# A change to a kernel

A Trainium2 kernel in Tile. Each change is traced through the code before it is run; then its result is given, and at the end why.

## The inputs

From the reference program:

~~~python
D_MODEL = 1024
BATCH = 1
SEQ = 256
DEPTH = 2
DEC_BATCH = 8
DEC_SEQ = 8
PAST_LEN = 1024
PAGE_SIZE = 128
SSM_GROUP = 16
SSM_GROUPS = D_MODEL // SSM_GROUP
SSM_STATE = 64
DT_MIN = 1e-3
DT_MAX = 1e-1
MLA_HEADS = 8
QK_NOPE = 128
QK_ROPE = 64
V_HEAD = 128
KV_LORA = 256
Q_LORA = 384
ROPE_BASE = 10000.0
Q_BLOCK = 128
MLA_SCALE = (QK_NOPE + QK_ROPE) ** -0.5
MEM_TOKENS = 256
MEM_HEADS = 4
MEM_HEAD_DIM = D_MODEL // MEM_HEADS
MEM_SCALE = MEM_HEAD_DIM ** -0.5
D_FF = 4 * D_MODEL
EPS = 1e-6
kernel_name = 'yoco_s5_mla_memory_decoder_step'
~~~

## The kernel

This version passes the check below. Parts that the changes do not touch are left out, as marked.

~~~python
from contextlib import ExitStack
import numpy as np
import concourse.bass as bass
import concourse.bacc as bacc
import concourse.tile as tile
from concourse import mybir
from concourse.bass_utils import run_bass_kernel_spmd
F32 = mybir.dt.float32
F32R = mybir.dt.float32r
I32 = mybir.dt.int32
AF = mybir.ActivationFunctionType
ALU = mybir.AluOpType
AX = mybir.AxisListType
PSUM = bass.MemoryType.PSUM
D = 1024
KD = D // 128
SEQ = 256
DB = 8
DS = 8
NT = SEQ + DB * DS
NS = DB * DS
PAST = 1024
PAGE = 128
NPG = PAST // PAGE
G, N, K = 64, 64, 16
L = DS
NC_P = SEQ // L
NCH = NC_P + DB
# ... lines 29 to 32 left out
MT = 256
MH = 4
FF = 4096
# ... lines 36 to 70 left out
def sub_ap(ap, offset, dims):
    return bass.AP(tensor=ap.tensor, offset=ap.offset + offset, ap=[list(ap.ap[0])] + [list(d) for d in dims])
class Trunk:
    def __init__(self, tc, I, O):
        self.tc, self.nc, self.I, self.O = tc, tc.nc, I, O
        self.mark = lambda name: None
# ... lines 77 to 80 left out
    def transpose(self, out, in_):
        b = in_.base_partition() if hasattr(in_, 'base_partition') else 0
        k = in_.shape[0]
        self.nc.tensor.transpose(out, in_, self.ident[b:b + k, b:b + k])
# ... lines 85 to 101 left out
        ps = self.ps_tp.tile([128, 512], F32, name="ss", tag="tp")
# ... lines 103 to 106 left out
    def rsqrt(self, ss, dim, extra=None, tag="r"):
        nc = self.nc
        n = ss.shape[1]
        rt = self.sm.tile([128, n], F32, name="rt", tag="rt" + tag, bufs=1)
        if extra is None:
            nc.scalar.activation(rt, ss, AF.Sqrt, bias=self.eps, scale=1.0 / dim)
        else:
            v = self.sm.tile([128, n], F32, name="rv", tag="rt" + tag, bufs=1)
            nc.vector.scalar_tensor_tensor(v, ss, 1.0 / dim, extra, op0=ALU.mult, op1=ALU.add)
            rt = self.sm.tile([128, n], F32, name="rt2", tag="rw", bufs=1)
# ... lines 117 to 122 left out
        raw = self.wp.tile([128, 1024], F32, name="wraw", bufs=self.WB[0])
        for shaper, src in srcs:
            nc.sync.dma_start(shaper(raw), src)
        hi = self.wp.tile([128, 1024], F32R, name="whi", bufs=self.WB[1])
# ... lines 127 to 131 left out
        nc.tensor.matmul(ps, wh, xh, start=start, stop=False)
        nc.tensor.matmul(ps, wh, xl, start=False, stop=False)
        nc.tensor.matmul(ps, wl, xh, start=False, stop=stop)
    def dense(self, W, KT, nb, xh, xl, evac, Gs, n=NT, pairs=None):
        Wv = W.rearrange("(k p) c -> p k c", p=128)
        b0 = 0
        gi = 0
        while b0 < nb:
# ... lines 140 to 143 left out
            for k0 in range(0, KT, kc):
# ... lines 145 to 148 left out
                else:
                    hw = w // 2
                    c0 = b0 // 2 * 128
# ... lines 152 to 162 left out
    def update(self, y, r, gpost, pres, stat=True):
        nc, h = self.nc, self.h
        st = self.stat_new()
        for j in range(KD):
# ... lines 167 to 169 left out
            for g, hi, lo in pres:
                nc.scalar.activation(hi[:, j, :], h[:, j, :], AF.Copy, scale=g(j))
                nc.vector.scalar_tensor_tensor(lo[:, j, :], h[:, j, :], g(j), hi[:, j, :].bitcast(F32),
                                               op0=ALU.mult, op1=ALU.subtract)
            if stat:
                self.stat_add(st, h[:, j, :])
        return st
    def gain(self, name, layer):
        base = (GAINS.index(name) * 2 + layer) * KD
        return lambda j: self.gT[:, base + j:base + j + 1]
    def xbuf(self):
        xh = self.xp.tile([128, KD, NT], F32R, name="xh")
        xl = self.xp.tile([128, KD, NT], F32R, name="xl")
        return xh, xl
    def build(self):
        tc, nc, I, O = self.tc, self.nc, self.I, self.O
        with ExitStack() as ctx:
            pool = lambda name, bufs=1, **k: ctx.enter_context(tc.tile_pool(name=name, bufs=bufs, **k))
            self.cp = pool("const")
            self.hp = pool("resid")
            self.sm = pool("small")
            self.wp = pool("weights")
            self.xp = pool("x")
# ... lines 193 to 199 stand in the diff
            self.ones = cp.tile([128, 128], F32, name="ones")
            nc.vector.memset(self.ones, 1.0)
            self.eps = cp.tile([128, 1], F32, name="eps")
# ... lines 203 to 210 left out
            ps = self.ps_tp.tile([128, 512], F32, name="gps", tag="tp")
            self.transpose(ps[:, :125], gn)
            nc.vector.tensor_copy(self.gT[:, :125], ps[:, :125])
            self.h = self.hp.tile([128, KD, NT], F32, name="h")
# ... lines 215 to 228 stand in the diff
    def load_x(self):
        nc, I, h = self.nc, self.I, self.h
        xt = []
        for i in range(3):
            t = self.wp.tile([128, 1024], F32, name="wraw", bufs=self.WB[0])
# ... lines 234 to 237 left out
            xt.append(t)
        st = self.stat_new()
        for j in range(KD):
            ps = self.ps_tp.tile([128, 512], F32, name="xps", tag="tp")
# ... lines 242 to 244 left out
            nc.vector.tensor_copy(h[:, j, :], ps[:, :NT])
            self.stat_add(st, h[:, j, :])
        self.r_x, _ = self.rsqrt(self.stat_sum(st), D)
    def store_y(self):
        nc, O, h = self.nc, self.O, self.h
        for i in range(3):
            n = 128 if i < 2 else NS
            t = self.wp.tile([128, 1024], F32, name="wraw", bufs=self.WB[0])
            for q in range(2):
                ps = self.ps_tp.tile([128, 512], F32, name="yps", tag="tp")
# ... lines 255 to 258 left out
                else:
                    nc.scalar.activation(t[:n, q * 512:(q + 1) * 512], ps[:n, :], AF.Copy)
            if i < 2:
# ... lines 262 to 269 stand in the diff
            nc.sync.dma_start(t, I['mem_prompt'][0, i * 128:(i + 1) * 128, :])
            mt.append(t)
        st = self.stat_new(MT)
        for j in range(KD):
            ps = self.ps_tp.tile([128, 512], F32, name="mps", tag="tp")
            for i in range(2):
                self.transpose(ps[:, i * 128:(i + 1) * 128], mt[i][:, j * 128:(j + 1) * 128])
            m = ps[:, :MT]
            nc.scalar.activation(xh[:, j, :MT], m, AF.Copy, scale=g(j))
            nc.vector.scalar_tensor_tensor(xl[:, j, :MT], m, g(j), xh[:, j, :MT].bitcast(F32),
                                           op0=ALU.mult, op1=ALU.subtract)
            self.stat_add(st, m)
        self.r_mem = mp.tile([128, MT], F32, name="r_mem")
        rt = mp.tile([128, MT], F32, name="rt_mem")
        nc.scalar.activation(rt, self.stat_sum(st), AF.Sqrt, bias=self.eps, scale=1.0 / D)
        nc.vector.reciprocal(self.r_mem, rt)
        self.r_memc = mp.tile([128, 2], F32, name="r_memc")
        ps = self.ps_tp.tile([128, 512], F32, name="mps2", tag="tp")
# ... lines 288 to 300 stand in the diff
        Wv = I['w_mem_v'][l].rearrange("(k p) c -> p k c", p=128)
        for half in range(2):
            pv = [self.ps_mm.tile([128, 512], F32, name="mm", tag="mm") for _ in range(2)]
            for k0 in range(0, KD, 2):
                hi, lo = self.load_chunk([(lambda t: t.rearrange("p (k c) -> p k c", c=512),
                                           Wv[:, k0:k0 + 2, half * 512:(half + 1) * 512])], 1024)
                for kk in range(2):
                    k = k0 + kk
                    s = slice(kk * 512, (kk + 1) * 512)
# ... lines 310 to 318 stand in the diff
                ps = self.ps_tp.tile([128, 512], F32, name="kps", tag="tp")
                for j in range(4):
# ... lines 321 to 327 stand in the diff
        eng.tensor_sub(outr, t1, t2)
# ... lines 329 to 342 stand in the diff
        with tc.tile_pool(name="ybuf", bufs=1) as yp:
            y = yp.tile([128, KD, NT], F32, name="y")
            st = self.stat_new()
            z1 = {}
            def evac(b, ps):
                grp, o = divmod(b, 4)
                if o < 2:
                    z1[o] = ps
                else:
                    j = grp * 2 + o - 2
                    sg = self.small("t_up", bufs=2)
                    nc.scalar.activation(sg, ps, AF.Sigmoid)
                    nc.vector.tensor_mul(y[:, j, :], z1[o - 2], sg)
                    self.stat_add(st, y[:, j, :])
            self.dense(I['w_glu'][0], KD, 2 * KD, lambda k: xh[:, k, :], lambda k: xl[:, k, :], evac, [4], pairs=D)
            r, _ = self.rsqrt(self.stat_sum(st), D)
            self.x = self.xbuf()
# ... lines 360 to 394 stand in the diff
        V.tensor_mul(w(3), ar, dt)
        A.activation(mag, w(3), AF.Exp)
        V.tensor_mul(ang, ai, dt)
        V.tensor_scalar(w(4), ang, 1.0 / (2 * np.pi), MAGIC, op0=ALU.mult, op1=ALU.add)
        V.tensor_scalar(w(4), w(4), MAGIC, None, op0=ALU.subtract)
        V.scalar_tensor_tensor(w(5), w(4), -C1, ang, op0=ALU.mult, op1=ALU.add)
        V.scalar_tensor_tensor(w(5), w(4), -C2, w(5), op0=ALU.mult, op1=ALU.add)
        V.scalar_tensor_tensor(w(5), w(4), -C3, w(5), op0=ALU.mult, op1=ALU.add)
        V.tensor_scalar(w(5), w(5), PI_IN, -PI_IN, op0=ALU.min, op1=ALU.max)
        A.activation(w(6), w(5), AF.Sin)
# ... lines 405 to 462 stand in the diff
        nc.sync.dma_start(gxn, I['norm_mix_pre'][0].rearrange("(g k) -> g k", k=K))
        V.tensor_copy(gx, gxn[:, None, :].to_broadcast([G, 8, K]))
        ps = tp("gups")
        self.transpose(ps[:, :G], gx.rearrange("g s k -> g (s k)"))
        V.tensor_copy(gU, ps[:, :G])
        dn = sp.tile([4, 4, 4, 32], F32, name="dn")
        V.memset(dn, 0.0)
        for hq in range(4):
            for q in range(4):
                g0 = (q // 2) * 32 + hq * 8 + (q % 2) * 4
                nc.sync.dma_start(dn[:, hq, q, 0:K], I['ssm_d'][0, g0 * K:(g0 + 4) * K].rearrange("(j k) -> j k", k=K))
        ps = tp("dps")
        for hq in range(4):
            self.transpose(ps[:, hq * 4:(hq + 1) * 4], dn[:, hq].rearrange("j q k -> j (q k)"))
        dT = sp.tile([128, 4, 4], F32, name="dT")
        V.tensor_copy(dT, ps[:, :16].rearrange("p (a b) -> p a b", a=4))
        dg = sp.tile([128, K], F32, name="dg")
        V.tensor_add(dg, self.ident[:, 0:K], self.ident[:, 32:32 + K])
        V.tensor_add(dg, dg, self.ident[:, 64:64 + K])
        V.tensor_add(dg, dg, self.ident[:, 96:96 + K])
        ps = tp("rps")
        for t in range(L):
# ... lines 485 to 502 stand in the diff
                for gl in range(8):
                    self.transpose(ps[:, gl * NCH:(gl + 1) * NCH], xr[:, gl].rearrange("p s k -> p (s k)"))
                g0 = hh * 32 + hq * 8
# ... lines 506 to 648 stand in the diff
                for s in range(L):
                    self.transpose(ps[:, s * NCH:(s + 1) * NCH],
                                   yc[hh * 64:hh * 64 + NCH, s].rearrange("c g k -> c (g k)"))
                j = hh * 4 + hq
                gt = self.small("t_up", bufs=2)
# ... lines 654 to 659 stand in the diff
        nc.vector.tensor_reduce(mx, ps, op=ALU.max, axis=AX.X)
        nc.vector.tensor_scalar(mx, mx, -scale, None, op0=ALU.mult)
        e = pool.tile([128, n], F32, name="e", bufs=3)
        s = pool.tile([128, 1], F32, name="s", bufs=4)
        nc.scalar.activation(e, ps, AF.Exp, bias=mx, scale=scale, accum_out=s)
        rs = pool.tile([128, 1], F32, name="rs", bufs=4)
        nc.vector.reciprocal(rs, s)
# ... lines 667 to 673 stand in the diff
        at = lambda name: self.ps_at.tile([128, 512], F32, name=name, tag="at")
        xh, xl = self.x
        r = self.r_next
# ... lines 677 to 682 stand in the diff
                V.tensor_mul(q[:, b, :], ps[:, :SEQ], r[:, :SEQ])
                V.tensor_mul(sub_ap(qm, b * 256, [[128, 2], [40, 4], [1, 8]]),
                             ps[:, SEQ:].rearrange("p (j i t) -> p j i t", j=2, i=4),
                             r[:, SEQ:].rearrange("p (j i t) -> p j i t", j=2, i=4))
            self.dense(I['w_mem_q'][l], KD, KD, lambda k: xh[:, k, :], lambda k: xl[:, k, :], evac, [4, 2])
            oh, ol = self.xbuf()
            self.mark(f'mas{l}')
            for j in range(2):
                sps = at("sps")
                vb = []
                for i in range(4):
                    b = 4 * j + i
                    kn = ap.tile([128, 2, D], F32, name="kn", bufs=2)
                    nc.sync.dma_start(kn, I['cache_mem_k'][l, b].rearrange("(i p) h d -> p i (h d)", p=128))
                    vv = ap.tile([128, 2, D], F32, name="vn", bufs=4)
                    nc.sync.dma_start(vv, I['cache_mem_v'][l, b].rearrange("(i p) h d -> p i (h d)", p=128))
                    vb.append(vv)
                    ktb = ap.tile([128, KD, MT], F32, name="ktb", bufs=2)
                    for b2 in range(4):
# ... lines 702 to 706 left out
                        dst = ktb[:, b2 * 2:b2 * 2 + 2, :].rearrange("p x m -> p (x m)")
# ... lines 708 to 739 left out
                src = ps[:, :256].rearrange("p (d h c) -> p h d c", d=2, h=4)
# ... lines 741 to 744 left out
            self.mark(f'map{l}')
            for h in range(MH):
                pt = ap.tile([128, 2, SEQ], F32, name="ptp", bufs=2)
                for qt in range(2):
                    sps = at("pps")
                    for db in range(2):
                        nc.tensor.matmul(sps[:, :MT], q[:, h * 2 + db, qt * 128:(qt + 1) * 128], kt[:, h * 2 + db, :],
                                         start=db == 0, stop=db == 1)
                    e, _ = self.softmax(ap, sps[:, :MT], MT, MEM_SCALE)
                    ps = tp("ptq")
                    for m in range(2):
                        self.transpose(ps[:, m * 128:(m + 1) * 128], e[:, m * 128:(m + 1) * 128])
                    A.activation(pt[:, :, qt * 128:(qt + 1) * 128], ps[:, :256].rearrange("p (m c) -> p m c", m=2), AF.Copy)
                for db in range(2):
# ... lines 759 to 761 left out
                                         start=m == 0, stop=m == 1)
                    b = h * 2 + db
# ... lines 764 to 770 stand in the diff
        nc = self.nc
        st = self.stat_new()
        def evac(b, ps):
            nc.scalar.activation(y[:, b, :], ps, AF.Copy)
            self.stat_add(st, ps)
        fh = oh if callable(oh) else (lambda k: oh[:, k, :])
        fl = ol if callable(ol) else (lambda k: ol[:, k, :])
        self.dense(W, KT, KD, fh, fl, evac, [2])
        self.mark('upd')
        r, _ = self.rsqrt(self.stat_sum(st), D, extra=extra)
        pres = []
        if pre is not None:
            self.x = self.xbuf()
            pres = [(self.gain(pre, l),) + tuple(self.x)]
        st = self.update(y, r, self.gain(post, l), pres, stat=not last)
        if not last:
            self.r_next, self.rt_next = self.rsqrt(self.stat_sum(st), D)
    def mlp(self, l):
        tc, nc, I = self.tc, self.nc, self.I
        V, A = nc.vector, nc.scalar
        xh, xl = self.x
        with tc.tile_pool(name="mlp", bufs=1) as hp:
# ... lines 793 to 797 left out
            hh = hp.tile([128, FF // 128, NT], F32R, name="hh")
# ... lines 799 to 811 left out
    def mla(self):
        tc, nc, I, O = self.tc, self.nc, self.I, self.O
        V, A = nc.vector, nc.scalar
        tp = lambda name: self.ps_tp.tile([128, 512], F32, name=name, tag="tp")
        at = lambda name: self.ps_at.tile([128, 512], F32, name=name, tag="at")
        h = self.h
        r, rt = self.r_next, self.rt_next
        with ExitStack() as ctx:
            pool = lambda name, bufs=1, **k: ctx.enter_context(tc.tile_pool(name=name, bufs=bufs, **k))
            mp = pool("mla")
# ... lines 822 to 836 left out
            with tc.tile_pool(name="mla1", bufs=1) as m1:
# ... lines 838 to 851 left out
                xh, xl = self.xbuf()
# ... lines 853 to 861 left out
                st = self.stat_new()
# ... lines 863 to 895 left out
                xh, xl = self.xbuf()
# ... lines 897 to 904 left out
                def evac_q(b, ps):
                    gq = self.gT[:, 122 + b:123 + b]
# ... lines 907 to 914 left out
                    t = self.wp.tile([128, 1024], F32, name="wraw", bufs=self.WB[0])
# ... lines 916 to 924 left out
                for hp in range(4):
                    c0 = hp * 384
# ... lines 927 to 953 left out
            with tc.tile_pool(name="mla2", bufs=1) as m2:
# ... lines 955 to 975 left out
                for hp in range(4):
                    for rb in range(2):
                        ps = at("pv")
                        pv = ps.rearrange("p (h q) -> p h q", h=2)
                        rc = slice(rb * 128, (rb + 1) * 128)
                        hs = slice(hp * 2, hp * 2 + 2)
# ... lines 982 to 986 left out
            with tc.tile_pool(name="mla3", bufs=1) as m3:
                self.mark('mla_s')
                qs_ = m3.tile([128, DB, HEADS, DS], F32, name="qs")
                for p in range(2):
                    src = qr[p * 64:(p + 1) * 64, :, SEQ:].rearrange("d hh (b t) -> d b hh t", t=DS)
                    for o in range(2):
                        dst = qs_[o * 64:(o + 1) * 64].rearrange("d b (hh p) t -> d b hh p t", p=2)[:, :, :, p, :]
# ... lines 994 to 996 left out
                for pr in range(4):
# ... lines 998 to 1001 left out
                    for bi in range(2):
# ... lines 1003 to 1005 left out
                        for pg in range(NPG):
                            i = b * NPG + pg
                            with ExitStack() as after:
                                if prev is not None:
                                    after.enter_context(tc.issue_after(prev.ins))
                                pv = nc.sync.value_load(pt[0:1, i:i + 1], min_val=0, max_val=clat.shape[0] - 1)
# ... lines 1012 to 1015 left out
                        for half in range(2):
                            for rb in range(2):
# ... lines 1018 to 1021 left out
                                dst = lt[:, rb, half * 512:(half + 1) * 512]
# ... lines 1023 to 1044 left out
                    pb = m3.tile([128, PAST + NS], F32, name="pb", bufs=1)
# ... lines 1046 to 1058 left out
                    for c0, cn in ((0, 4), (4, 4), (8, 1)):
# ... lines 1060 to 1063 left out
                        dst = ptS[:rows, c0:c0 + cn, :].rearrange("p a b -> p (a b)")
# ... lines 1065 to 1112 left out
def kernel(**inputs):
    nc = bacc.Bacc("TRN2", target_bir_lowering=False, num_devices=1)
    arrays, I, O = {}, {}, []
    host = {n: inputs[n] for n in INPUTS}
    host.update(shape_constants())
    for name, a in host.items():
        a = np.ascontiguousarray(a)
        arrays[f"in_{name}"] = a
        I[name] = nc.dram_tensor(f"in_{name}", a.shape, mybir.dt.from_np(a.dtype), kind="ExternalInput").ap()
# ... lines 1122 to 1127 left out
~~~

## The check

Each version is built for the chip and then run in the instruction-level simulator with its race detector on. The run must end, and the outputs must be finite and agree with the reference within bounds. A version can fail by a data race, a semaphore race, a deadlock, NaN or inf, wrong values, a read of memory that it has not written, or a refusal by the build. The simulator fills memory that was never written with NaN and refuses most reads of bytes that still belong to an earlier tile. Tile gives a tile its slot at its first write; tiles of one tag take their slots in the order in which the code first writes them, while other ready work may be reordered; a deadlock over slots is found when the kernel is built. The race detector takes semaphore waits and drains, with what follows from them, as order. Queue order serves between TensorE's matmuls and transposes, except in the row-tile case below; on another engine it does not order a compute instruction's write after an earlier compute instruction's read, whatever the distance. It also counts as data races, when nothing orders them, two engines on one PSUM bank and 32-partition quadrant, reads included; two matmuls from different row tiles of one tiling mode into one bank and quadrant; and two Pool instructions in which different Q7 cores both read or both write the same 16 partitions, the cores being counted from each operand's start partition. A wait on an engine's compute instruction covers its earlier compute instructions. Most reads of SBUF or PSUM bytes last written under another tensor's name are refused, padding included.

## Change 1, to the kernel above

~~~diff
--- before.py
+++ after.py
@@ -193,7 +193,7 @@
             self.ps_mm = pool("ps_mm", 4, space=PSUM)
             self.ps_tp = pool("ps_tp", 2, space=PSUM)
             self.ps_at = pool("ps_at", 2, space=PSUM)
-            self.WB = (4, 2, 2)
+            self.WB = (3, 2, 2)
             cp = self.cp
             self.ident = cp.tile([128, 128], F32, name="ident")
             nc.sync.dma_start(self.ident, I['c_ident'])
@@ -215,14 +215,15 @@
             self.mark('load_x')
             self.load_x()
             with tc.tile_pool(name="memkv", bufs=1) as mp:
-                kt, v = self.mem_kv(0, mp)
-                self.s5()
-                self.mem_attention(0, kt, v)
+                x0 = self.mem_prepare(0, mp)
+                self.s5(lambda: self.mem_kv(0, mp, x0))
+                kt = self.kv0
+                self.mem_attention(0, kt)
             self.mlp(0)
             with tc.tile_pool(name="memkv1", bufs=1) as mp:
-                kt, v = self.mem_kv(1, mp)
+                kt = self.mem_kv(1, mp, self.mem_prepare(1, mp))
                 self.mla()
-                self.mem_attention(1, kt, v)
+                self.mem_attention(1, kt)
             self.mlp(1)
             self.mark('store')
             self.store_y()
@@ -262,8 +263,11 @@
                 nc.sync.dma_start(O[0][0, i * 128:(i + 1) * 128, :], t)
             else:
                 nc.sync.dma_start(O[1].rearrange("b t d -> (b t) d"), t[:NS])
-    def mem_prepare(self, mp, g, xh, xl):
+    def mem_prepare(self, l, mp):
         nc, I = self.nc, self.I
+        self.mark(f'memp{l}')
+        g = self.gain('mem_in_norm', l)
+        xh, xl = self.xbuf()
         mt = []
         for i in range(2):
             t = self.wp.tile([128, 1024], F32, name="wraw", bufs=self.WB[0])
@@ -288,13 +292,12 @@
         for i in range(2):
             self.transpose(ps[:, i:i + 1], self.r_mem[0:1, i * 128:(i + 1) * 128])
         nc.vector.tensor_copy(self.r_memc, ps[:, 0:2])
-    def mem_kv(self, l, mp):
+        return xh, xl
+    def mem_kv(self, l, mp, x):
         nc, I, O = self.nc, self.I, self.O
-        xh, xl = self.xbuf()
         self.mark(f'memkv{l}')
-        self.mem_prepare(mp, self.gain('mem_in_norm', l), xh, xl)
+        xh, xl = x
         kt = mp.tile([128, KD, MT], F32, name="kt")
-        v = mp.tile([128, 2, D], F32, name="v")
         def evac(b, ps):
             nc.vector.tensor_mul(kt[:, b, :], ps, self.r_mem)
         self.dense(I['w_mem_k'][l], KD, KD, lambda k: xh[:, k, :MT], lambda k: xl[:, k, :MT], evac, [2], n=MT)
@@ -310,9 +313,10 @@
                     for i in range(2):
                         ms = slice(i * 128, (i + 1) * 128)
                         self.mm3(pv[i], xh[:, k, ms], xl[:, k, ms], hi[:, s], lo[:, s], k == 0, k == KD - 1)
+            t = self.wp.tile([128, 1024], F32, name="wraw", bufs=self.WB[0]).rearrange("p (i c) -> p i c", i=2)
             for i in range(2):
-                nc.scalar.activation(v[:, i, half * 512:(half + 1) * 512], pv[i], AF.Copy, scale=self.r_memc[:, i:i + 1])
-        nc.scalar.dma_start(O[11][l, 0].rearrange("(i p) h d -> p i (h d)", p=128), v)
+                nc.scalar.activation(t[:, i], pv[i], AF.Copy, scale=self.r_memc[:, i:i + 1])
+            nc.scalar.dma_start(O[11][l, 0].rearrange("(i p) h d -> p i (h d)", p=128)[:, :, half * 512:(half + 1) * 512], t)
         for i in range(2):
             t = self.wp.tile([128, 1024], F32, name="wraw", bufs=self.WB[0])
             for q in range(2):
@@ -321,7 +325,7 @@
                     self.transpose(ps[:, j * 128:(j + 1) * 128], kt[:, q * 4 + j, i * 128:(i + 1) * 128])
                 nc.scalar.activation(t[:, q * 512:(q + 1) * 512], ps, AF.Copy)
             nc.scalar.dma_start(O[10][l, 0, i * 128:(i + 1) * 128].rearrange("p h d -> p (h d)"), t)
-        return kt, v
+        return kt
     def cmul(self, eng, outr, outi, ar, ai, br, bi, t1, t2):
         eng.tensor_mul(t1, ar, br)
         eng.tensor_mul(t2, ai, bi)
@@ -329,14 +333,13 @@
         eng.tensor_mul(t1, ar, bi)
         eng.tensor_mul(t2, ai, br)
         eng.tensor_add(outi, t1, t2)
-    def s5(self):
+    def s5(self, fill):
         tc, nc, I, O = self.tc, self.nc, self.I, self.O
         y = None
         with ExitStack() as ctx:
             pool = lambda name, bufs=1, **k: ctx.enter_context(tc.tile_pool(name=name, bufs=bufs, **k))
-            sp = pool("s5")
-            s8 = pool("s5_8k", 3)
-            self.s5_scan(sp, s8)
+            self.s5_scan(pool("s5"), pool)
+            self.kv0 = fill()
         xh, xl = self.gh, self.gl
         self.mark('glu')
         yp = ctx_y = None
@@ -360,35 +363,37 @@
             st = self.update(y, r, self.gain('norm_mix_post', 0),
                              [(self.gain('norm_mem_pre', 0),) + tuple(self.x)])
             self.r_next, _ = self.rsqrt(self.stat_sum(st), D)
-    def s5_scan(self, sp, s8):
-        nc, I, O = self.nc, self.I, self.O
+    def s5_scan(self, sp, pool):
+        tc, nc, I, O = self.tc, self.nc, self.I, self.O
         V, A = nc.vector, nc.scalar
         tp = lambda name: self.ps_tp.tile([128, 512], F32, name=name, tag="tp")
         at = lambda name: self.ps_at.tile([128, 512], F32, name=name, tag="at")
         self.mark('s5par')
-        an = sp.tile([32, 3, 128], F32, name="an")
-        nc.sync.dma_start(an[:, 0].rearrange("p (h n) -> p h n", h=2), I['ssm_a_re'][0].rearrange("(h g) n -> g h n", h=2))
-        nc.sync.dma_start(an[:, 1].rearrange("p (h n) -> p h n", h=2), I['ssm_a_im'][0].rearrange("(h g) n -> g h n", h=2))
-        ld = sp.tile([32, 2], F32, name="ld")
-        nc.sync.dma_start(ld, I['ssm_log_dt'][0].rearrange("(h g) -> g h", h=2))
-        V.tensor_copy(an[:, 2].rearrange("p (h n) -> p h n", h=2), ld[:, :, None].to_broadcast([32, 2, N]))
+        par = tc.tile_pool(name="s5par", bufs=1)
+        pp = par.__enter__()
+        an = pp.tile([G, 3, 2, N], F32, name="an")
+        ld = pp.tile([G, 1], F32, name="ld")
+        for d in range(2):
+            nc.sync.dma_start(an[:, 0, d], I['ssm_a_re'][0])
+            nc.sync.dma_start(an[:, 1, d], I['ssm_a_im'][0])
+        nc.sync.dma_start(ld, I['ssm_log_dt'].rearrange("l g -> g l"))
+        V.tensor_copy(an[:, 2], ld[:, :, None].to_broadcast([G, 2, N]))
         nat = {}
         for nm in ('ssm_b_re', 'ssm_b_im', 'ssm_c_re', 'ssm_c_im'):
-            t = s8.tile([32, 2048], F32, name="nat", tag="s8")
-            if '_b_' in nm:
-                nc.sync.dma_start(t.rearrange("p (h x) -> p h x", h=2), I[nm][0].rearrange("(h g) a b -> g h (a b)", h=2))
-            else:
-                for hh in range(2):
-                    nc.sync.dma_start(t.rearrange("p (k h n) -> p k h n", k=K, h=2)[:, :, hh],
-                                      I[nm][0, hh * 32:(hh + 1) * 32])
+            t = pp.tile([G, 2048], F32, name="nat", bufs=4)
+            for d in range(2):
+                if '_b_' in nm:
+                    nc.sync.dma_start(t[:, d * 1024:(d + 1) * 1024], I[nm][0].rearrange("g n k -> g (n k)"))
+                else:
+                    nc.sync.dma_start(t.rearrange("p (k d n) -> p k d n", k=K, d=2)[:, :, d], I[nm][0])
             nat[nm] = t
-        AR = sp.tile([128, 3, 32], F32, name="AR")
+        AR = pp.tile([128, 3, G], F32, name="AR")
         ps = tp("aps")
         for i in range(3):
-            self.transpose(ps[:, i * 32:(i + 1) * 32], an[:, i])
-        V.tensor_copy(AR, ps[:, :96].rearrange("p (i g) -> p i g", i=3))
+            self.transpose(ps[:, i * G:(i + 1) * G], an[:, i].rearrange("p d n -> p (d n)"))
+        V.tensor_copy(AR, ps[:, :3 * G].rearrange("p (i g) -> p i g", i=3))
         ar, ai = AR[:, 0], AR[:, 1]
-        W = sp.tile([128, 16, 32], F32, name="W")
+        W = pp.tile([128, 10, G], F32, name="W")
         w = lambda i: W[:, i]
         dt, mag, ang = w(0), w(1), w(2)
         A.activation(dt, AR[:, 2], AF.Exp)
@@ -405,58 +410,73 @@
         A.activation(w(7), w(5), AF.Sin, scale=0.5)
         V.tensor_mul(w(8), w(7), w(7))
         V.tensor_scalar(w(8), w(8), -2.0, 1.0, op0=ALU.mult, op1=ALU.add)
-        PR = sp.tile([128, 9, 32], F32, name="PR")
-        PI = sp.tile([128, 9, 32], F32, name="PI")
+        PR = pp.tile([128, 9, G], F32, name="PR")
+        PI = pp.tile([128, 9, G], F32, name="PI")
         V.memset(PR[:, 0], 1.0)
         V.memset(PI[:, 0], 0.0)
         V.tensor_mul(PR[:, 1], mag, w(8))
         V.tensor_mul(PI[:, 1], mag, w(6))
-        T1 = sp.tile([128, 4, 32], F32, name="T1")
-        T2 = sp.tile([128, 4, 32], F32, name="T2")
-        bc = lambda ap, m: ap[:, None, :].to_broadcast([128, m, 32])
+        T1 = pp.tile([128, 8, G], F32, name="T1")
+        T2 = pp.tile([128, 8, G], F32, name="T2")
+        bc = lambda ap, m: ap[:, None, :].to_broadcast([128, m, G])
         for m in (1, 2, 4):
             self.cmul(V, PR[:, m + 1:2 * m + 1], PI[:, m + 1:2 * m + 1], PR[:, 1:m + 1], PI[:, 1:m + 1],
                       bc(PR[:, m], m), bc(PI[:, m], m), T1[:, :m], T2[:, :m])
-        PRr = sp.tile([128, 32, 8], F32, name="PRr")
-        PIr = sp.tile([128, 32, 8], F32, name="PIr")
-        for s in range(L):
-            V.tensor_copy(PRr[:, :, s], PR[:, 7 - s])
-            V.tensor_copy(PIr[:, :, s], PI[:, 7 - s])
-        V.tensor_mul(w(9), ar, ar)
-        V.tensor_mul(w(10), ai, ai)
-        V.tensor_add(w(9), w(9), w(10))
-        V.reciprocal(w(10), w(9))
-        V.tensor_scalar(w(11), PR[:, 1], -1.0, None, op0=ALU.add)
-        V.tensor_mul(w(12), w(11), ar)
-        V.tensor_mul(w(13), PI[:, 1], ai)
-        V.tensor_add(w(12), w(12), w(13))
-        V.tensor_mul(w(12), w(12), w(10))
-        V.tensor_mul(w(13), PI[:, 1], ar)
-        V.tensor_mul(w(14), w(11), ai)
-        V.tensor_sub(w(13), w(13), w(14))
-        V.tensor_mul(w(13), w(13), w(10))
-        cor, coi = w(12), w(13)
-        BB = s8.tile([128, 2, 32, K], F32, name="tq", tag="tmp4", bufs=2)
-        BR, BI = BB[:, 0], BB[:, 1]
-        CR = sp.tile([128, 32, K], F32, name="CR")
-        CI = sp.tile([128, 32, K], F32, name="CI")
-        pb = []
-        for nm, c in (('ssm_b_re', False), ('ssm_b_im', False), ('ssm_c_re', True), ('ssm_c_im', True)):
-            p = tp("bcps")
+        V.tensor_mul(w(0), ar, ar)
+        V.tensor_mul(w(1), ai, ai)
+        V.tensor_add(w(0), w(0), w(1))
+        V.reciprocal(w(1), w(0))
+        V.tensor_scalar(w(2), PR[:, 1], -1.0, None, op0=ALU.add)
+        V.tensor_mul(w(3), w(2), ar)
+        V.tensor_mul(w(4), PI[:, 1], ai)
+        V.tensor_add(w(3), w(3), w(4))
+        V.tensor_mul(w(8), w(3), w(1))
+        V.tensor_mul(w(3), PI[:, 1], ar)
+        V.tensor_mul(w(4), w(2), ai)
+        V.tensor_sub(w(3), w(3), w(4))
+        V.tensor_mul(w(9), w(3), w(1))
+        cor, coi = w(8), w(9)
+        top, bot = slice(0, 64), slice(64, 128)
+        QX = sp.tile([128, G, L], F32, name="QX")
+        QY = sp.tile([128, G, L], F32, name="QY")
+        X1 = sp.tile([128, 9, G], F32, name="X1")
+        Y1 = sp.tile([128, 9, G], F32, name="Y1")
+        A.activation(X1[top], PR[top], AF.Copy)
+        A.activation(X1[bot], PI[bot], AF.Copy)
+        A.activation(Y1[top], PI[top], AF.Copy, scale=-1.0)
+        A.activation(Y1[bot], PR[bot], AF.Copy)
+        rev = lambda ap: sub_ap(ap, L - 1, [[-1, L], [L, G]])
+        cb = lambda ap: ap[:, None, :].to_broadcast([128, L, G])
+        V.tensor_mul(T1, X1[:, :L], cb(cor))
+        V.tensor_mul(T2, Y1[:, :L], cb(coi))
+        V.tensor_add(rev(QX), T1, T2)
+        V.tensor_mul(T1, Y1[:, :L], cb(cor))
+        V.tensor_mul(T2, X1[:, :L], cb(coi))
+        V.tensor_sub(rev(QY), T1, T2)
+        A.activation(X1[bot], PI[bot], AF.Copy, scale=-1.0)
+        A.activation(Y1[bot], PR[bot], AF.Copy, scale=-1.0)
+        a8r = sp.tile([128, 2, 32], F32, name="a8r")
+        a8i = sp.tile([128, 2, 32], F32, name="a8i")
+        for hs, go in ((top, 0), (bot, 32)):
+            gs = slice(go, go + 32)
+            V.tensor_copy(a8r[hs], PR[hs, 8, None, gs].to_broadcast([64, 2, 32]))
+            V.tensor_scalar(a8i[hs, 0], PI[hs, 8, gs], -1.0, None, op0=ALU.mult)
+            V.tensor_copy(a8i[hs, 1], PI[hs, 8, gs])
+        mats = {}
+        for nm in ('ssm_b_re', 'ssm_b_im', 'ssm_c_re', 'ssm_c_im'):
+            if '_re' in nm:
+                mm_ = sp.tile([128, 2, G * K + 12 * L], F32, name="m_" + nm[4], tag="bmat" if '_b_' in nm else "cmat")
+            m = mm_[:, int('_im' in nm), :G * K].rearrange("p (g k) -> p g k", k=K)
             t = nat[nm]
-            for k in range(K):
-                src = t[:, k * 128:(k + 1) * 128] if c else t.rearrange("p (n k) -> p n k", k=K)[:, :, k]
-                self.transpose(p[:, k * 32:(k + 1) * 32], src)
-            pv = p.rearrange("p (k g) -> p g k", k=K)
-            if c:
-                A.activation(CR if nm == 'ssm_c_re' else CI, pv, AF.Copy)
-            else:
-                A.activation(BR if nm == 'ssm_b_re' else BI, pv, AF.Copy)
-        tb = s8.tile([128, 2, 32, K], F32, name="tq", tag="tmp4", bufs=2)
-        bR = sp.tile([128, 32, K], F32, name="bR")
-        bI = sp.tile([128, 32, K], F32, name="bI")
-        cb = lambda ap: ap[:, :, None].to_broadcast([128, 32, K])
-        self.cmul(V, bR, bI, cb(cor), cb(coi), BR, BI, tb[:, 0], tb[:, 1])
+            for half in range(2):
+                p = tp("bcps")
+                for x in range(8):
+                    k = half * 8 + x
+                    src = t.rearrange("p (n k) -> p n k", k=K)[:, :, k] if '_b_' in nm else t[:, k * 128:(k + 1) * 128]
+                    self.transpose(p[:, x * G:(x + 1) * G], src)
+                A.activation(m[:, :, half * 8:half * 8 + 8], p.rearrange("p (k g) -> p g k", k=8), AF.Copy)
+            mats[nm] = m
+        BR, BI, CR, CI = (mats[nm] for nm in ('ssm_b_re', 'ssm_b_im', 'ssm_c_re', 'ssm_c_im'))
         gU = sp.tile([128, G], F32, name="gU")
         gx = sp.tile([G, 8, K], F32, name="gx")
         gxn = sp.tile([G, K], F32, name="gxn")
@@ -485,18 +505,20 @@
             self.transpose(ps[:NCH, t:t + 1], self.r_x[0:1, t::L])
         rC = sp.tile([NCH, L], F32, name="rC")
         V.tensor_copy(rC, ps[:NCH, :L])
+        par.__exit__(None, None, None)
+        s8 = pool("s5w")
         self.mark('s5U')
         U = sp.tile([128, G * NCH + 24], F32, name="U")
         V.memset(U[:, G * NCH:], 0.0)
         UG = U[:, :G * NCH].rearrange("p (g c) -> p g c", c=NCH)
         for hq in range(4):
-            xc = s8.tile([NCH, L, 2, 128], F32, name="xc", tag="s8")
+            xc = s8.tile([NCH, L, 2, 128], F32, name="xc", tag="s8", bufs=2)
             for hh in range(2):
                 cs = hh * 512 + hq * 128
                 nc.scalar.dma_start(xc[:NC_P, :, hh], I['x_prompt'][0].rearrange("(c s) d -> c s d", s=L)[:, :, cs:cs + 128])
                 nc.scalar.dma_start(xc[NC_P:, :, hh], I['x_sample'][:, :, cs:cs + 128])
             for hh in range(2):
-                xr = s8.tile([NCH, 8, L, K], F32, name="tq", tag="tmp4", bufs=2)
+                xr = s8.tile([NCH, 8, L, K], F32, name="tq", tag="tmp4", bufs=3)
                 V.tensor_mul(xr, xc[:, :, hh].rearrange("p s (g k) -> p g s k", k=K),
                              rC[:, None, :, None].to_broadcast([NCH, 8, L, K]))
                 ps = tp("ups")
@@ -506,143 +528,118 @@
                 V.tensor_mul(UG[:, g0:g0 + 8], ps[:, :NT].rearrange("p (g c) -> p g c", c=NCH),
                              gU[:, g0:g0 + 8, None].to_broadcast([128, 8, NCH]))
         self.mark('s5R')
-        HW = 32 * NCH + 24
-        H = sp.tile([128, 2, HW], F32, name="H")
-        Hv = H[:, :, :32 * NCH].rearrange("p r (g c) -> p r g c", c=NCH)
+        H = sp.tile([128, 2, 32, NCH], F32, name="H")
         F = sp.tile([128, 2, 32, 1 + DB], F32, name="F")
-        V.memset(H[:, :, 32 * NCH:], 0.0)
-        V.memset(Hv[:, :, :, 0], 0.0)
+        V.memset(H[:, :, :, 0], 0.0)
         for ri, nm in enumerate(('cache_ssm_re', 'cache_ssm_im')):
-            hn = s8.tile([32, DB, 2, N], F32, name="hn", tag="s8")
+            hn = s8.tile([32, DB, 2, N], F32, name="hn", tag="s8", bufs=2)
             for hh in range(2):
                 nc.scalar.dma_start(hn[:, :, hh], I[nm][0, :, hh * 32:(hh + 1) * 32].rearrange("b g n -> g b n"))
             ps = tp("h0ps")
             for b in range(DB):
-                self.transpose(ps[:, b * 32:(b + 1) * 32], hn[:, b])
-            A.activation(Hv[:, ri, :, NC_P:], ps[:, :256].rearrange("p (b g) -> p g b", b=DB), AF.Copy)
+                self.transpose(ps[:, b * 32:(b + 1) * 32], hn[:, b].rearrange("p h n -> p (h n)"))
+            A.activation(H[:, ri, :, NC_P:], ps[:, :256].rearrange("p (b g) -> p g b", b=DB), AF.Copy)
+        p4 = lambda ap, gs: ap[:, gs, :, None].to_broadcast([128, 8, L, K])
+        b4 = lambda ap, gs: ap[:, gs, None, :].to_broadcast([128, 8, L, K])
+        bz = sp.tile([128, 65 * K], F32, name="bz")
+        nc.gpsimd.memset(bz[:, 64 * K:], 0.0)
         for hq in range(4):
-            gs = slice(8 * hq, 8 * hq + 8)
-            rb = s8.tile([128, 2, 8, L, K], F32, name="rb", tag="s8")
-            t1 = s8.tile([128, 8, L, K], F32, name="tq", tag="tmp4", bufs=2)
-            t2 = s8.tile([128, 8, L, K], F32, name="tq", tag="tmp4", bufs=2)
-            b4 = lambda ap: ap[:, gs, None, :].to_broadcast([128, 8, L, K])
-            p4 = lambda ap: ap[:, gs, :, None].to_broadcast([128, 8, L, K])
-            self.cmul(V, rb[:, 0], rb[:, 1], b4(bR), b4(bI), p4(PRr), p4(PIr), t1, t2)
-            rt = s8.tile([128, 2, 8, 128], F32, name="rt", tag="s8")
-            for ri in range(2):
+            rt = s8.tile([128, 2, 8, 128], F32, name="rt", tag="s8", bufs=2)
+            for hh in range(2):
+                gs = slice(hh * 32 + 8 * hq, hh * 32 + 8 * hq + 8)
+                rb = s8.tile([128, 8, L, K], F32, name="tq", tag="tmp4", bufs=3)
+                t1 = s8.tile([128, 8, L, K], F32, name="tq", tag="tmp4", bufs=3)
+                V.tensor_mul(rb, b4(BR, gs), p4(QX, gs))
+                V.tensor_mul(t1, b4(BI, gs), p4(QY, gs))
+                V.tensor_add(rb, rb, t1)
+                b0 = (hq * 16 + hh * 8) * K
+                A.activation(bz[:, b0:b0 + 8 * K].rearrange("p (g k) -> p g k", k=K), rb[:, :, L - 1], AF.Copy)
                 for half in range(2):
                     ps = tp("rps")
                     for x in range(4):
-                        self.transpose(ps[:, x * 128:(x + 1) * 128],
-                                       rb[:, ri, half * 4 + x].rearrange("p s k -> p (s k)"))
-                    A.activation(rt[:, ri, half * 4:half * 4 + 4], ps.rearrange("p (x c) -> p x c", x=4), AF.Copy)
+                        self.transpose(ps[:, x * 128:(x + 1) * 128], rb[:, half * 4 + x].rearrange("p s k -> p (s k)"))
+                    A.activation(rt[:, hh, half * 4:half * 4 + 4], ps.rearrange("p (x c) -> p x c", x=4), AF.Copy)
             for ri in range(2):
                 ps = at("sps")
                 for gl in range(8):
                     for hh in range(2):
                         g = hh * 32 + hq * 8 + gl
                         nc.tensor.matmul(ps[hh * 64:(hh + 1) * 64, gl * NCH:(gl + 1) * NCH],
-                                         rt[:, ri, gl, hh * 64:(hh + 1) * 64], UG[:, g], start=True, stop=True)
+                                         rt[:, hh, gl, ri * 64:(ri + 1) * 64], UG[:, g], start=True, stop=True)
                 psv = ps[:, :NT].rearrange("p (g c) -> p g c", c=NCH)
-                V.tensor_copy(Hv[:, ri, gs, 1:NC_P], psv[:, :, 0:NC_P - 1])
-                V.tensor_copy(F[:, ri, gs, :], psv[:, :, NC_P - 1:])
-        self.mark('s5rec')
-        a8r = sp.tile([128, 2, 32], F32, name="a8r")
-        a8i = sp.tile([128, 2, 32], F32, name="a8i")
-        for ri in range(2):
-            V.tensor_copy(a8r[:, ri], PR[:, 8])
-        V.tensor_scalar(a8i[:, 0], PI[:, 8], -1.0, None, op0=ALU.mult)
-        V.tensor_copy(a8i[:, 1], PI[:, 8])
-        m1 = sp.tile([128, 2, 32], F32, name="m1", bufs=2)
-        for c in range(1, NC_P):
-            src = Hv[:, :, :, c]
-            dst = Hv[:, :, :, c + 1] if c < NC_P - 1 else F[:, :, :, 0]
-            m1 = sp.tile([128, 2, 32], F32, name="m1", bufs=2)
-            m2 = sp.tile([128, 2, 32], F32, name="m2", bufs=2)
-            V.tensor_mul(m2[:, 0], Hv[:, 1, :, c], a8i[:, 0])
-            V.tensor_mul(m2[:, 1], Hv[:, 0, :, c], a8i[:, 1])
-            V.tensor_mul(m1, src, a8r)
-            V.tensor_add(m2, m2, dst)
-            V.tensor_add(dst, m1, m2)
-        tf = [sp.tile([128, 32, DB], F32, name=f"tf{i}") for i in range(2)]
-        a8 = lambda ap: ap[:, :, None].to_broadcast([128, 32, DB])
-        hr, hi_ = Hv[:, 0, :, NC_P:], Hv[:, 1, :, NC_P:]
-        V.tensor_mul(tf[0], hr, a8(PR[:, 8]))
-        V.tensor_mul(tf[1], hi_, a8(a8i[:, 0]))
-        V.tensor_add(tf[0], tf[0], tf[1])
-        V.tensor_add(F[:, 0, :, 1:], F[:, 0, :, 1:], tf[0])
-        V.tensor_mul(tf[0], hr, a8(PI[:, 8]))
-        V.tensor_mul(tf[1], hi_, a8(PR[:, 8]))
-        V.tensor_add(tf[0], tf[0], tf[1])
-        V.tensor_add(F[:, 1, :, 1:], F[:, 1, :, 1:], tf[0])
-        for ri in range(2):
-            fo = s8.tile([32, 1 + DB, 2, N], F32, name="fo", tag="s8")
-            for c0, cn in ((0, 1), (1, 4), (5, 4)):
-                ps = tp("fps")
-                for c in range(cn):
-                    self.transpose(ps[:32, c * 128:(c + 1) * 128], F[:, ri, :, c0 + c])
-                A.activation(fo[:, c0:c0 + cn], ps[:32, :cn * 128].rearrange("p (c h n) -> p c h n", c=cn, h=2), AF.Copy)
+                gq = slice(8 * hq, 8 * hq + 8)
+                A.activation(H[:, ri, gq, 1:NC_P], psv[:, :, 0:NC_P - 1], AF.Copy)
+                A.activation(F[:, ri, gq, :], psv[:, :, NC_P - 1:], AF.Copy)
+        def out_side(hq):
+            ca = []
+            q4 = lambda ap, gs: ap[:, 1:9, gs].rearrange("p t g -> p g t")[:, :, :, None].to_broadcast([128, 8, L, K])
+            E = nc.gpsimd
             for hh in range(2):
-                nc.scalar.dma_start(O[2 + ri][0, 0, hh * 32:(hh + 1) * 32], fo[:, 0, hh])
-                nc.scalar.dma_start(O[4 + ri][0, :, hh * 32:(hh + 1) * 32].rearrange("b g n -> g b n"), fo[:, 1:, hh])
-        self.mark('s5out')
-        self.gh, self.gl = self.xbuf()
-        for hq in range(4):
-            gs = slice(8 * hq, 8 * hq + 8)
-            ca = s8.tile([128, 2, 8, 9, K], F32, name="ca", tag="ca", bufs=2)
-            t1 = s8.tile([128, 8, L, K], F32, name="tq", tag="tmp4", bufs=2)
-            t2 = s8.tile([128, 8, L, K], F32, name="tq", tag="tmp4", bufs=2)
-            E = nc.gpsimd
-            c4 = lambda ap: ap[:, gs, None, :].to_broadcast([128, 8, L, K])
-            q4 = lambda ap: ap[:, 1:9, gs].rearrange("p t g -> p g t")[:, :, :, None].to_broadcast([128, 8, L, K])
-            A.activation(ca[:, 0, :, 0], CR[:, gs], AF.Copy)
-            A.activation(ca[:, 1, :, 0], CI[:, gs], AF.Copy, scale=-1.0)
-            E.tensor_mul(t1, c4(CR), q4(PR))
-            E.tensor_mul(t2, c4(CI), q4(PI))
-            E.tensor_sub(ca[:, 0, :, 1:], t1, t2)
-            E.tensor_mul(t1, c4(CR), q4(PI))
-            E.tensor_mul(t2, c4(CI), q4(PR))
-            V.scalar_tensor_tensor(ca[:, 1, :, 1:], t1, -1.0, t2, op0=ALU.mult, op1=ALU.subtract)
-            bz = s8.tile([128, 2, 8, 32], F32, name="bz", tag="bz", bufs=1)
-            nc.gpsimd.memset(bz[:, :, :, K:], 0.0)
-            A.activation(bz[:, 0, :, :K], bR[:, gs], AF.Copy)
-            A.activation(bz[:, 1, :, :K], bI[:, gs], AF.Copy)
+                gs = slice(hh * 32 + 8 * hq, hh * 32 + 8 * hq + 8)
+                c = s8.tile([128, 8, 9, K], F32, name="ca", tag="ca", bufs=3)
+                ca.append(c)
+                A.activation(c[top, :, 0], CR[top, gs], AF.Copy)
+                A.activation(c[bot, :, 0], CI[bot, gs], AF.Copy, scale=-1.0)
+                t1 = s8.tile([128, 8, L, K], F32, name="tq", tag="tmp4", bufs=3)
+                E.tensor_mul(c[:, :, 1:], b4(CR, gs), q4(X1, gs))
+                E.tensor_mul(t1, b4(CI, gs), q4(Y1, gs))
+                E.tensor_add(c[:, :, 1:], c[:, :, 1:], t1)
             ps = at("kps")
             for j in range(4):
                 for q in range(4):
                     u = q * 4 + j
-                    hh, gl = divmod(u, 8)
-                    for ri in range(2):
-                        nc.tensor.matmul(ps[q * 32:(q + 1) * 32, j * 128:(j + 1) * 128],
-                                         bz[hh * 64:(hh + 1) * 64, ri, gl, :],
-                                         ca[hh * 64:(hh + 1) * 64, ri, gl, 0:L, :],
-                                         start=ri == 0, stop=ri == 1)
+                    nc.tensor.matmul(ps[q * 32:(q + 1) * 32, j * 128:(j + 1) * 128], bz[:, (hq * 16 + u) * K:(hq * 16 + u) * K + 32],
+                                     ca[u // 8][:, u % 8, 0:L, :], start=True, stop=True)
             kk = s8.tile([128, L, 4, K], F32, name="kk", tag="kk", bufs=1)
             A.activation(kk, ps.rearrange("p (j t k) -> p t j k", j=4, t=L), AF.Copy)
             dd = s8.tile([128, 4, K], F32, name="dd", tag="dd", bufs=1)
             V.tensor_mul(dd, dT[:, hq, :, None].to_broadcast([128, 4, K]), dg[:, None, :].to_broadcast([128, 4, K]))
             V.tensor_add(kk[:, 0], kk[:, 0], dd)
-            tt = s8.tile([128, L, 16, K], F32, name="tt", tag="s8")
+            tt = s8.tile([128, L, 16, K], F32, name="tt", tag="tt", bufs=2)
             nc.gpsimd.memset(tt, 0.0)
             for s in range(L):
                 for q in range(4):
                     nc.sync.dma_start(tt[s * K:(s + 1) * K, s:, q * 4:(q + 1) * 4, :],
                                       kk[q * 32:q * 32 + K, 0:L - s])
-            yc = s8.tile([128, L, 8, K], F32, name="yc", tag="yc", bufs=1)
+            return ca, tt
+        self.mark('s5out')
+        sides = [out_side(0), out_side(1)]
+        self.mark('s5rec')
+        neg = lambda c: sub_ap(H, 32 * NCH + c, [[-32 * NCH, 2], [NCH, 32]])
+        for c in range(1, NC_P):
+            src = H[:, :, :, c]
+            dst = H[:, :, :, c + 1] if c < NC_P - 1 else F[:, :, :, 0]
+            m1 = sp.tile([128, 2, 32], F32, name="m1", bufs=2)
+            m2 = sp.tile([128, 2, 32], F32, name="m2", bufs=2)
+            V.tensor_mul(m2, neg(c), a8i)
+            V.tensor_mul(m1, src, a8r)
+            V.tensor_add(m2, m2, dst)
+            V.tensor_add(dst, m1, m2)
+        HW = G * NCH
+        HS = sp.tile([128, HW + 24], F32, name="HS", tag="bmat")
+        V.memset(HS[:, HW:], 0.0)
+        HV = HS[:, :HW].rearrange("p (h g c) -> p h g c", h=2, c=NCH)
+        A.activation(HV[bot, 0], H[top, 1], AF.Copy)
+        V.tensor_copy(HV[top, 0], H[top, 0])
+        A.activation(HV[top, 1], H[bot, 0], AF.Copy)
+        V.tensor_copy(HV[bot, 1], H[bot, 1])
+        self.mark('s5out')
+        self.gh, self.gl = self.xbuf()
+        for hq in range(4):
+            ca, tt = sides[hq] if hq < 2 else out_side(hq)
+            yc = s8.tile([128, L, 8, K], F32, name="tq", tag="tmp4", bufs=3)
             for half in range(2):
                 ps = at("yps")
                 for x in range(4):
                     gl = half * 4 + x
-                    for hh in range(2):
-                        g = hh * 32 + hq * 8 + gl
-                        o = ps[hh * 64:(hh + 1) * 64, x * 128:(x + 1) * 128]
-                        nc.tensor.matmul(o, U[:, g * NCH:g * NCH + 64], tt[:, :, hh * 8 + gl, :], start=True, stop=False)
-                    for ri in range(2):
+                    for st in range(2):
                         for hh in range(2):
+                            g = hh * 32 + hq * 8 + gl
                             o = ps[hh * 64:(hh + 1) * 64, x * 128:(x + 1) * 128]
-                            hc = (hq * 8 + gl) * NCH
-                            nc.tensor.matmul(o, H[hh * 64:(hh + 1) * 64, ri, hc:hc + 64],
-                                             ca[hh * 64:(hh + 1) * 64, ri, gl, 1:, :], start=False, stop=ri == 1)
+                            if st == 0:
+                                nc.tensor.matmul(o, U[:, g * NCH:g * NCH + 64], tt[:, :, hh * 8 + gl, :], start=True, stop=False)
+                            else:
+                                nc.tensor.matmul(o, HS[:, g * NCH:g * NCH + 64], ca[hh][:, gl, 1:, :], start=False, stop=True)
                 A.activation(yc[:, :, half * 4:half * 4 + 4, :], ps.rearrange("p (x s k) -> p s x k", x=4, s=L), AF.Copy)
             for hh in range(2):
                 ps = tp("ytp")
@@ -654,6 +651,28 @@
                 A.activation(gt.rearrange("p (c s) -> p c s", s=L),
                              ps[:, :NT].rearrange("p (s c) -> p c s", s=L), AF.Gelu)
                 self.split(self.gh[:, j, :], self.gl[:, j, :], gt)
+        self.mark('s5fin')
+        tf = [sp.tile([128, 32, DB], F32, name=f"tf{i}") for i in range(2)]
+        a8 = lambda ap: ap[:, :, None].to_broadcast([128, 32, DB])
+        hr, hi_ = H[:, 0, :, NC_P:], H[:, 1, :, NC_P:]
+        V.tensor_mul(tf[0], hr, a8(a8r[:, 0]))
+        V.tensor_mul(tf[1], hi_, a8(a8i[:, 0]))
+        V.tensor_add(tf[0], tf[0], tf[1])
+        V.tensor_add(F[:, 0, :, 1:], F[:, 0, :, 1:], tf[0])
+        V.tensor_mul(tf[0], hr, a8(a8i[:, 1]))
+        V.tensor_mul(tf[1], hi_, a8(a8r[:, 0]))
+        V.tensor_add(tf[0], tf[0], tf[1])
+        V.tensor_add(F[:, 1, :, 1:], F[:, 1, :, 1:], tf[0])
+        for ri in range(2):
+            fo = s8.tile([32, 1 + DB, 2, N], F32, name="fo", tag="s8", bufs=2)
+            for c0, cn in ((0, 1), (1, 4), (5, 4)):
+                ps = tp("fps")
+                for c in range(cn):
+                    self.transpose(ps[:32, c * 128:(c + 1) * 128], F[:, ri, :, c0 + c])
+                A.activation(fo[:, c0:c0 + cn], ps[:32, :cn * 128].rearrange("p (c h n) -> p c h n", c=cn, h=2), AF.Copy)
+            for hh in range(2):
+                nc.scalar.dma_start(O[2 + ri][0, 0, hh * 32:(hh + 1) * 32], fo[:, 0, hh])
+                nc.scalar.dma_start(O[4 + ri][0, :, hh * 32:(hh + 1) * 32].rearrange("b g n -> g b n"), fo[:, 1:, hh])
     def softmax(self, pool, ps, n, scale, norm=True):
         nc = self.nc
         mx = pool.tile([128, 1], F32, name="mx", bufs=4)
@@ -667,7 +686,7 @@
         if norm:
             nc.vector.tensor_scalar(e, e, rs, None, op0=ALU.mult)
         return e, rs
-    def mem_attention(self, l, kt, v):
+    def mem_attention(self, l, kt):
         tc, nc, I, O = self.tc, self.nc, self.I, self.O
         V, A = nc.vector, nc.scalar
         tp = lambda name: self.ps_tp.tile([128, 512], F32, name=name, tag="tp")
@@ -677,6 +696,8 @@
         with tc.tile_pool(name="ma", bufs=1) as ap:
             self.mark(f'mq{l}')
             q = ap.tile([128, KD, SEQ], F32, name="q")
+            v = ap.tile([128, 2, D], F32, name="v")
+            nc.sync.dma_start(v, O[11][l, 0].rearrange("(i p) h d -> p i (h d)", p=128))
             qm = ap.tile([128, KD, 256], F32, name="qm")
             nc.gpsimd.memset(qm, 0.0)
             def evac(b, ps):
@@ -764,7 +785,8 @@
                     A.activation(oh[:, b, :SEQ], ops[:, :SEQ], AF.Copy)
                     V.tensor_sub(ol[:, b, :SEQ], ops[:, :SEQ], oh[:, b, :SEQ].bitcast(F32))
             self.x = (oh, ol)
-            y = ap.tile([128, KD, NT], F32, name="y")
+        with tc.tile_pool(name="ybuf", bufs=1) as yp:
+            y = yp.tile([128, KD, NT], F32, name="y")
             self.mark(f'mo{l}')
             self.out_proj(I['w_mem_o'][l], KD, oh, ol, y, 'norm_mem_post', 'norm_mlp_pre', l)
     def out_proj(self, W, KT, oh, ol, y, post, pre, l, extra=None, last=False):
~~~

### Trace

1. Diff in order.
- `self.WB` goes from (4,2,2) to (3,2,2): tag wraw has 3 slots.
- `build`, `mem_prepare` and `mem_kv` are split. x0 (tags xh, xl, one slot each) is filled before `s5`, and `mem_kv(0)` runs as `fill` after `s5_scan`.
- V values leave through a wraw tile to O[11]. `mem_attention` loads `v` back from O[11], and `y` moves to a pool opened after "ma" closes.
- S5 parameters move to pool s5par, closed before s5w opens. They use 64 groups duplicated on both partition halves, with new QX, QY, X1, Y1 and tags bmat, cmat.
- `bz` becomes one [128, 1040] tile. `rb` stacks re over im. H loses its padding, and HS (tag bmat) is new.
- `out_side` is called for hq 0 and 1 before the recurrence. ca has 3 slots, tt 2, tmp4 3.
- The sample-state finish moves last.

2. wraw with three slots. `load_x` appends three tiles and holds all three, which fits. `mem_prepare` holds two. In `mem_kv`, `t` is first written after the half's last matmul, and its release waits only for the store. The next half's `raw` tiles queue behind it without feeding it. No cycle.

3. x0 against gh. x0 is read by the matmuls of `mem_kv(0)`, which stand in the code after `self.gh, self.gl = self.xbuf()` and its writes in `self.split(...)`. With one slot, does gh wait for ever? gh's first write needs x0's release, and therefore the K and V matmuls. Those need x0 (ready), weights from wp, mm slots, and evacuations to kt or wraw. `s5_scan` uses only tags tp and at in PSUM, and its visible tiles take no wp slot. The tp users of `mem_kv` (`kps`) read kt, not x0. While gh waits, two t_up tiles, the tp slots and the `yc` tiles behind them can stall, and none of them feeds a K or V matmul. Work that is ready may pass blocked work, so the matmuls run, x0 is freed, and gh follows.

4. ca with three slots. `sides = [out_side(0), out_side(1)]` needs four ca tiles. The fourth waits for side 0's first tile, last read by yps of hq 0.
- Does that yps need the fourth? It needs U, tt(0), HS and ca of side 0. HS needs H after the recurrence, which uses m1, m2 and a8r, not ca.
- kps(1) starts at j=0, q=0 with u=0 on the third ca, takes one at slot and stops at u=8. yps takes the other at slot for both halves in turn.
- t1 for the fourth ca holds one tmp4 slot and yc takes another of the three. tt has two slots, for sides 0 and 1, and kk(0) has been released.
- After the yps(0) matmuls the fourth ca is written and kps(1) finishes. No cycle.

5. Tag bmat. HS's first write needs the last reads of BR and BI, which are the `rb` products of s5R, all earlier. CR and CI are under cmat, so `out_side(2)` and `out_side(3)` still find them. After `par.__exit__`, is any pp tile read? The later names are QX, QY, X1, Y1, BR, BI, CR, CI, a8r, a8i, gU, dT, dg, rC: all from `sp`. PR and PI are last read before the exit.

6. Parameter algebra. X1 = (PR; PI) and Y1 = (-PI; PR).
- QX top is PR·cor − PI·coi, and its bottom is PI·cor + PR·coi. QY = Y1·cor − X1·coi gives (−im; re). `rb = BR*QX + BI*QY` is then re over im.
- `rev` begins at offset 7 with steps −1 and 8: s=0, g=0 is element 7; s=7, g=63 is 504. The range 0..511 is covered once, so slot s holds power 7−s.
- X1 and Y1 bottoms are then negated, giving ca = re over −im, so one 128-row contraction yields cr·br − ci·bi.
- `w(8)` still held the cosine term when `PR[:, 1]` was made, and is overwritten later. W's ten slots cover index 9.

7. Layouts. `an` transposes [64,128] into [128,64], columns to 192. For b, "p (n k)" has n = 128 = (d n); for c, each k slice of 128 columns is (d n). Both halves receive the same values. T1 is [128,8,64], matching the `[:, :L]` operands. For `ld`, "l g -> g l" fits [64,1] if the leading size is 1. The input's declaration is not printed, and the removed line takes index 0.

8. bz. A matmul takes 32 columns from (hq·16+u)·16. At hq=0, u=0 it reads 0..31, at hq=0, u=15 it reads 240..271 (the last 16 are hq=1's data, already written in s5R), at hq=3, u=15 it reads 1008..1039, of which the last 16 are the zeroed tail. The extra 16 output rows are finite, and `kk[q * 32:q * 32 + K]` drops them.

9. Recurrence. `neg(c)` starts at 1280+c with step −1280: im, then re. m2 = (−PI·im, PI·re) and m1 = PR·(re, im), which matches the complex product. c=1 writes H[2], c=30 writes H[31], c=31 writes F[...,0]. `H[:, :, :, 0]` is zeroed and 1..31 and 32..39 are filled by copies, so no unwritten read.

10. HS. Its four copies cover both partition halves and both group halves, 2560 columns, and the memset covers 24. g=63 reads 2520..2583, inside 2584. Two copies move between partition bases 0 and 64 on ScalarE, at quadrant starts. Each Vector copy keeps its base.

11. PSUM. In yps each x starts hh 0 on partitions 0-63 and hh 1 on 64-127, then accumulates both. The PSUM page of the Trainium skill says a start clears bits per bank and quadrant, so the next x's start comes only after the previous sums are complete. kps and sps have single-matmul groups, so cleared bits do no harm. All these matmuls now contract over 128 rows, so no two row tiles meet in a bank. GpSimd touches only SBUF, always from partition 0.

12. Space during `fill`. s5: about 61.7 kB (U 10336, bmat 10336, H 10240, cmat 8960, bz 4160, QX and QY 4096, X1 and Y1 4608, the rest small). s5w: 16384+12288+13824+2048+256+16384 = 61184. With x 20480, kt and companions 10272, h 10240 and wp 28672 the sum is about 192.5 kB of about 212,800 B, leaving about 20 kB for const and small, whose full lists are left out.

13. v through DRAM. Two scalar-queue stores write O[11][l,0], columns 0..511 and 512..1023; `nc.sync.dma_start(v, O[11][l, 0]...)` reads all of it. The DMA page of the Trainium skill says only a completion wait orders these. The read names the same DRAM tensor as the writes, in code order, so the dependency is visible to the framework that places the waits. If DRAM accesses were not tracked this would race; no printed line settles it. The bytes are complete and fp32, so the values match the former SBUF copy. `y` in its later pool is written after "ma" closes, while oh and ol live in pool x.

14. Finish. `tf` uses a8r, −PI and PI with the proper signs; H's last columns are never modified, and F is completed before `fo` is transposed. Nothing found fails. The riskiest new access is the read of O[11]; it rests on tracking through the shared tensor name. Next come the late release of x0 and the fourth ca, closed in steps 3 and 4 because their readers need nothing from the blocked tiles. The forecast is a pass.

Verdict before the run: it passes the check (chance of passing: 75 in 100).

### Result

The version passed the check.

## Why change 1 passed

A near version deadlocked:

~~~text
DeadlockException: Deadlock detected!
Tile wraw_1825 (needed by I-1826, InstDMACopy from kernel.py::125) is waiting for a slot of tag 'wraw' (without tag= or offset=, a tile's tag is its name) of pool 'weights' (bufs=3); all of that tag's slots are held by wraw_1650, wraw_1652, wraw_1795.
Tile whi_1797 (needed by I-1799, InstActivation from kernel.py::79) is waiting for a slot of tag 'whi' (without tag= or offset=, a tile's tag is its name) of pool 'weights' (bufs=2); all of that tag's slots are held by whi_1733, whi_1763.
[cut]
~~~

From that version to this one:

~~~diff
--- before.py
+++ after.py
@@ -216,10 +216,11 @@
             self.load_x()
             with tc.tile_pool(name="memkv", bufs=1) as mp:
-                self.s5(lambda: self.mem_kv(0, mp))
+                x0 = self.mem_prepare(0, mp)
+                self.s5(lambda: self.mem_kv(0, mp, x0))
                 kt = self.kv0
                 self.mem_attention(0, kt)
             self.mlp(0)
             with tc.tile_pool(name="memkv1", bufs=1) as mp:
-                kt = self.mem_kv(1, mp)
+                kt = self.mem_kv(1, mp, self.mem_prepare(1, mp))
                 self.mla()
                 self.mem_attention(1, kt)
@@ -263,6 +264,9 @@
             else:
                 nc.sync.dma_start(O[1].rearrange("b t d -> (b t) d"), t[:NS])
-    def mem_prepare(self, mp, g, xh, xl):
+    def mem_prepare(self, l, mp):
         nc, I = self.nc, self.I
+        self.mark(f'memp{l}')
+        g = self.gain('mem_in_norm', l)
+        xh, xl = self.xbuf()
         mt = []
         for i in range(2):
@@ -289,9 +293,9 @@
             self.transpose(ps[:, i:i + 1], self.r_mem[0:1, i * 128:(i + 1) * 128])
         nc.vector.tensor_copy(self.r_memc, ps[:, 0:2])
-    def mem_kv(self, l, mp):
+        return xh, xl
+    def mem_kv(self, l, mp, x):
         nc, I, O = self.nc, self.I, self.O
-        xh, xl = self.xbuf()
         self.mark(f'memkv{l}')
-        self.mem_prepare(mp, self.gain('mem_in_norm', l), xh, xl)
+        xh, xl = x
         kt = mp.tile([128, KD, MT], F32, name="kt")
         def evac(b, ps):
~~~

One slot per tag decides it: `self.xp = pool("x")` has `bufs=1`, so `xbuf()` users succeed one another in the order of their first writes. `x0 = self.mem_prepare(0, mp)` now runs before `self.s5(...)`, so x0 precedes `self.gh`. x0's last readers are the K and V matmuls. They need weights, `mm` slots and evacuation to `kt` or wraw, and nothing from the stalled GELU writes, although they are written later. They finish, then gh gets its slots.

In the near version `self.xbuf()` stood inside `mem_kv`, called after `s5_scan` had taken gh. The memory tiles waited for gh's release, which needs the GLU matmuls. The two `mt` tiles stay held until their transposes finish, and those stall on `ps` tiles whose reader writes `xh`. K chunks cannot retire without `xh`. The message fits: wraw_1650 and wraw_1652 are likely `mt`, wraw_1795 a weight chunk, and whi_1733 and whi_1763 chunks waiting for matmuls. wraw_1825 and whi_1797 then get no slot, so the GLU weights behind them never load and gh is never freed. The slot rule comes from the check and the message; the cycle comes from the code. The kernel before the change called `mem_kv` before `s5`, which gave the same safe order.

The trace in hindsight. The forecast was right. Step 3 decided it: it asks whether gh waits for ever on x0, and closes on the readers of x0 needing nothing from the blocked tiles. Step 4 closes the fourth `ca` tile in the same way. Recounted: s5 61,664 B, s5w 61,184 B, the total 192,512 B; `bz` ends at 1039 and HS at 2583. Step 13 rested on a guess about DRAM tracking, step 7 on an unprinted shape, step 12 on left-out pool contents. The pass settles these for this build in the simulator: the `v` reload was ordered, `ld` fitted and the space sufficed. It shows nothing about a chip run.

To carry over. When work is moved past another user of a one-slot tag, list the first writes of that tag in code order, and check that each holder's last readers need nothing, weight slots included, from the tiles waiting behind it.
